# A change to a kernel

A Trainium2 kernel in raw Bass. Each change is traced through the code before it is run; then its result is given, and at the end why.

## The inputs

From the reference program:

~~~python
D_MODEL = 1024
BATCH = 1
SEQ = 256
DEPTH = 2
N_A_LAYERS = DEPTH // 2
N_B_LAYERS = DEPTH - N_A_LAYERS
EPS = 1e-6
NEG_INF = -1e30
GDN_QK_HEADS = 8
GDN_V_HEADS = 16
GDN_HEAD_DIM = 128
GDN_QK_DIM = GDN_QK_HEADS * GDN_HEAD_DIM
GDN_V_DIM = GDN_V_HEADS * GDN_HEAD_DIM
GDN_CONV_DIM = 2 * GDN_QK_DIM + GDN_V_DIM
GDN_IN_DIM = GDN_CONV_DIM + GDN_V_DIM + 2 * GDN_V_HEADS
GDN_CONV_WIDTH = 4
GDN_CHUNK = 64
SWA_Q_HEADS = 16
SWA_KV_HEADS = 4
SWA_GROUP = SWA_Q_HEADS // SWA_KV_HEADS
SWA_HEAD_DIM = 64
SWA_WINDOW = 128
SWA_BLOCK = 128
REL_BUCKETS = 32
REL_MAX_DISTANCE = 128
D_FF = 2816
FFN_CONV_WIDTH = 3
DEPTH_2 = 1
CHUNK = 64
Q_BLOCK = 128
GLA_HEADS = 4
GLA_DK = 128
GLA_DV = 256
GLA_LOWRANK = 16
GLA_GATE_TEMP = 16.0
MLA_HEADS = 8
MLA_Q_LORA = 384
MLA_KV_LORA = 256
MLA_NOPE = 128
MLA_ROPE = 64
MLA_V = 128
ROPE_THETA = 10000.0
D_FF_2 = ((8 * D_MODEL // 3 + 255) // 256) * 256
NORM_EPS = 1e-6
D_IN = sum(IN_SPLITS)
GLA_WIDTH = GLA_HEADS * GLA_DV
def setup_inputs(seed=0):
    out = dict(first_inputs(seed))
    for name, value in second_inputs(seed + 1).items():
        if name != "x":
            out[name + "_2"] = value
    return out
def setup_inputs(seed=0):
    import zlib
    import numpy as np
    out = dict(_drawn_inputs(seed))
    spreads = {}
    factors = {'kv_norm_w': 6.245,
     'b_norm_w': 8.0,
     'b_sinks': 15.092,
     'gla_norm_2': 27.816,
     'q_norm_2': 8.0,
     'kv_norm_2': 8.0,
     'b_gate_2': 8.0,
     'post_mix_norm_2': 3.307,
     'pre_ffn_norm_2': 3.408,
     'post_ffn_norm_2': 49.477,
     'b_a2_2': 3.87}
    for name, (base, spread) in spreads.items():
        noise = np.random.default_rng([zlib.crc32(name.encode()), seed]).standard_normal(out[name].shape)
        drawn = base * np.exp(spread * noise) if base else spread * noise
        out[name] = jnp.asarray(drawn.astype(out[name].dtype))
    for name, factor in factors.items():
        out[name] = (out[name] * factor).astype(out[name].dtype)
    return out
~~~

## The kernel

This version passes the check below. Parts that the changes do not touch are left out, as marked.

~~~python
from contextlib import ExitStack
import numpy as np
import concourse.bass as bass
from concourse import mybir
F32 = mybir.dt.float32
F32R = mybir.dt.float32r
I32 = mybir.dt.int32
ALU = mybir.AluOpType
ACT = mybir.ActivationFunctionType
AX = mybir.AxisListType
P = 128
SEQ, NT = 256, 2
D, KD = 1024, 8
UNIT = 1024
RING = 6
EPS = 1e-6
BIG = 1e30
VH = 16
QKH = 8
HD = 128
FF, NF = 2816, 22
AH, AHD = 16, 64
LEVELS = 7
GH, GDV = 4, 256
MH = 8
QL, KVL = 384, 256
BANDX = 383
PLAN = [("ba", 1), ("qkv", 32), ("z", 16), ("wout", 16), ("ffn0", 3 * NF), ("kv", 4), ("wq", 8), ("wo", 8),
# ... lines 29 to 35 left out
UNITS = _n
COLS = [("a_norm", 8), ("ffn0_norm", 8), ("kv_norm", 8), ("b_norm", 8), ("ffn1_norm", 8),
# ... lines 38 to 44 left out
NCOLS = _n
TABS = [("ident", 128), ("buckets", 384), ("ones", 128), ("tri", 128), ("future", 128), ("levels", LEVELS * 64),
# ... lines 47 to 51 left out
NTABS = _n
class Named(dict):
    def __getattr__(self, name):
        return self[name]
def unit(k, i=0):
    return Named(u=k + RING * i, q=k // RING + i, s=k % RING,
                           first=isinstance(i, int) and k + RING * i < RING)
def build(nc, x, stream, cols, tabs, rows, w_a2, rel_table, positions, out, band_scratch):
    with ExitStack() as ctx:
        def sb(name, shape, dt=F32):
            return ctx.enter_context(nc.sbuf_tensor(name, shape, dt))
        def sem(name):
            return ctx.enter_context(nc.semaphore(name))
        def sems(stage, names):
            return Named(**{n: sem(f"{stage}_{n}") for n in names.split()})
# ... lines 67 to 81 left out
        AREA = 19100
# ... lines 83 to 92 left out
        ps = [ctx.enter_context(nc.psum_tensor(f"bank{b}", [P, 512], F32)) for b in range(8)]
        def tabv(name):
            n = dict(TABS)[name]
            return tab[:, TAB[name]:TAB[name] + n]
        def colv(name, i=0, step=1):
            c = COL[name] + i
            return col[:, c:c + 1] if isinstance(c, int) else col[:, bass.ds(c, 1)]
# ... lines 100 to 102 left out
        def load_unit(sp, n):
            if not n.first:
                sp.wait_ge(lo_ready, n.u - RING + 1)
            src = stream[n.u] if isinstance(n.u, int) else stream[bass.ds(n.u, 1)].rearrange("a p c -> p (a c)")
            sp.dma_start(raw[:, n.s, :], src).then_inc(landed[n.s], 16)
        def round_unit(act, n):
            act.wait_ge(landed[n.s], 16 * n.q + 16)
            if not n.first:
                act.wait_ge(unit_done, n.u - RING + 1)
            act.activation(whi[:, n.s, :], raw[:, n.s, :], ACT.Copy).then_inc(hi_ready, 1)
        def rest_of_unit(pool, n):
            pool.wait_ge(hi_ready, n.u + 1)
            pool.tensor_tensor(wlo[:, n.s, :], raw[:, n.s, :], whi[:, n.s, :].bitcast(F32),
                               ALU.subtract).then_inc(lo_ready, 1)
        def refill(act, n):
            k = n if isinstance(n, Named) else unit(n)
            if isinstance(k.u, int) and k.u + RING >= UNITS:
                return
            round_unit(act, Named(u=k.u + RING, q=k.q + 1, s=k.s, first=False))
        def three(out_ap, a_hi, a_lo, b_hi, b_lo, start, stop):
            nc.tensor.matmul(out_ap, a_hi, b_hi, start=start, stop=False)
            nc.tensor.matmul(out_ap, a_hi, b_lo, start=False, stop=False)
            return nc.tensor.matmul(out_ap, a_lo, b_hi, start=False, stop=stop)
# ... lines 126 to 137 left out
        def tokens_still(pe, n, banks, slots, width, ah, al, first, last, halves_first=False):
            pe.wait_ge(lo_ready, n.u + 1)
            halves = len(banks[0])
            order = [(t, h) for t in range(NT) for h in range(halves)]
            if halves_first:
                order = [(t, h) for h in range(halves) for t in range(NT)]
            for t, h in order:
                tok = slice(t * P, t * P + P)
                for i, k in enumerate(slots):
                    w0 = (i * halves + h) * width
                    w = slice(w0, w0 + width)
                    mm = three(banks[t][h], ah[:, k, tok], al[:, k, tok], whi[:, n.s, w],
                               wlo[:, n.s, w], first and i == 0, last and i == len(slots) - 1)
            mm.then_inc(unit_done, 1)
        def chain(eng, name):
            s, n = sem(name), [0]
            def link(ins):
                n[0] += 1
                ins.then_inc(s, 1)
                eng.wait_ge(s, n[0])
            return link
# ... lines 159 to 161 left out
        def inverse_root(dve, y, w, n, eps, tmp):
            dve_link(dve.tensor_scalar(w, w, 1.0 / n, eps, ALU.mult, ALU.add))
            dve_link(dve.tensor_scalar(y.bitcast(I32), w.bitcast(I32), -0.5, float(0x5F3759DF), ALU.mult, ALU.add))
            for _ in range(3):
                dve_link(dve.tensor_tensor(tmp, y, w, ALU.mult))
                dve_link(dve.scalar_tensor_tensor(tmp, tmp, -0.5, y, ALU.mult, ALU.mult))
                dve_link(dve.scalar_tensor_tensor(y, tmp, 1.5, y, ALU.add, ALU.mult))
        def inverse_root_of_one(dve, y, w, n, eps, tmp):
            dve_link(dve.tensor_scalar(w, w, -0.5 / n, -0.5 * eps, ALU.mult, ALU.add))
            dve_link(dve.tensor_scalar(y.bitcast(I32), w.bitcast(I32), -0.5,
                                       float(0x5F3759DF - 0x400000 - 0x40000000), ALU.mult, ALU.add))
            for _ in range(3):
                dve_link(dve.scalar_tensor_tensor(tmp, w, y, y, ALU.mult, ALU.mult))
                dve_link(dve.scalar_tensor_tensor(y, tmp, 1.5, y, ALU.add, ALU.mult))
        TURNS = {"a": [("a_norm", 0)], "ffn0": [("ffn0_norm", 0)], "b": [("kv_norm", 0), ("b_norm", 8)],
                 "attn": [(None, 0)], "ffn1": [("ffn1_norm", 0)], "mix": [("pre_mix", 0)],
                 "gla": [("gla_norm", 0)], "mla": [(None, 8)], "mixed": [(None, 0)],
                 "ffn2": [("pre_ffn", 0)]}
        TR = sems("turn", "ready turned hi lo")
        TB, _i, _c = {}, 0, 0
        for _k, _v in TURNS.items():
            _c += 8 * len(_v)
            TB[_k] = Named(ready=4 * _i, halves_first=_k in ("attn", "gla", "mla", "mixed"), turned=4 * _i, split=_c - 8 * len(_v), done=_c)
            _i += 1
        def weight_of(name, k):
            return 1.0 if name is None else colv(name, k % 2 if name == "gla_norm" else k)
        def keep_clock(pe, bank, n):
            for _ in range(n // 4):
                pe.matmul(bank[:], ident, tab[:, 0:512], start=True, stop=True)
            for _ in range(n % 4):
                pe.matmul(bank[:, 0:P], ident, ident, start=True, stop=True)
        def turn_pe(pe, key, src, before=0, between=0, after=0):
            b = TB[key]
            keep_clock(pe, ps[7], before)
            order = [(t, pair) for t in range(NT) for pair in range(4)]
            if b.halves_first:
                order = [(t, pair) for pair in range(4) for t in range(NT)]
            for i, (t, pair) in enumerate(order):
                half = pair // 2
                if i == 4:
                    keep_clock(pe, ps[3], between)
                if pair % 2 == 0:
                    pe.wait_ge(TR.ready, b.ready + 1 + (2 * half + t if b.halves_first else 2 * t + half))
                for k in (2 * pair, 2 * pair + 1):
                    c = k % 2 * SEQ + t * P
                    mm = pe.transpose(ps[4 + pair][:, c:c + P], src[:, t, k * P:k * P + P], ident)
                if t == NT - 1:
                    mm.then_inc(TR.turned, 1)
            keep_clock(pe, ps[3], after)
        def split_of(key, copy=0):
            n = len(TURNS[key])
            return lambda k: TB[key].split + 2 * n * (k // 2) + 2 * copy + k % 2 + 1
        def turn_act(act, key):
            for pair in range(4):
                act.wait_ge(TR.turned, TB[key].turned + pair + 1)
                for name, slot in TURNS[key]:
                    for k in (2 * pair, 2 * pair + 1):
                        act.activation(xhi[:, slot + k, :], ps[4 + pair][:, k % 2 * SEQ:k % 2 * SEQ + SEQ],
                                       ACT.Copy, scale=weight_of(name, k)).then_inc(TR.hi, 1)
# ... lines 221 to 230 left out
        NORMS = {k: i for i, k in enumerate(["a", "ffn0", "b", "ffn1", "final", "mix", "post_mix",
                                             "ffn2", "post_ffn"])}
        squares, rescaled = sem("squares"), sem("rescaled")
        HALVES = [(t, h, slice(h * 512, h * 512 + 512)) for t in range(NT) for h in range(2)]
        def norm_act(act, key, ready, value, src=None):
            for i, (t, h, cols) in enumerate(HALVES):
                st = 8 * NORMS[key] + i
                act.wait_ge(ready, value(t, h))
                act.activation(scr[:, t, cols], src[t][h] if src else resid[:, t, cols], ACT.Square,
                               accum_out=stat[:, st:st + 1]).then_inc(squares, 1)
# ... lines 241 to 258 left out
        FS = {f: sems(f"ffn{f}", "first tap conv silu act hi lo resid") for f in range(3)}
# ... lines 260 to 262 left out
        ACC = [[ps[0][:], ps[1][:]], [ps[2][:], ps[3][:]]]
        def ffn_unit(f, j, i, what):
            b = BASE[f"ffn{f}"]
            if what == "down":
                return unit(b + 3 * j + 4 if j < NF - 1 else b + 3 * NF - 1, i)
            half = 0 if what == "gate" else 1
            return unit(b + half if j == 0 else b + 3 * j - 1 + half, i)
# ... lines 270 to 272 left out
            def up(j, i, reused):
                for half, what in enumerate(("gate", "val")):
                    if reused:
                        pe.wait_ge(bank_free, per_tile * (j - 2) + 2 * per_tile * i + (half + 1 if conv else 1))
                    weights_still(pe, ffn_unit(f, j, i, what), [ps[4 + j % 2 * 2 + half][:, 0:SEQ]], KD, 0,
                                  None if reused or j or half else split_of(f"ffn{f}"))
            def down(j, i, first=False, last=False):
                pe.wait_ge(s.lo, j + 2 * i + 1)
                p = j % 2
                tokens_still(pe, ffn_unit(f, j, i, "down"), ACC, [0], 512, fhi[:, p:p + 1, :],
                             flo[:, p:p + 1, :], first, last)
# ... lines 284 to 361 left out
        def add_residual(dve, last_unit, done):
            dve.wait_ge(unit_done, last_unit + 1)
            for t in range(NT):
                for h in range(2):
                    r = resid[:, t, h * 512:h * 512 + 512]
                    dve.tensor_tensor(r, r, ACC[t][h], ALU.add).then_inc(done, 1)
        CV = sems("qkv", "first tap conv silu square turned copied_v copied_k")
        GT = sems("gate", "copied ba exp absx logs g beta cum cum_copied")
# ... lines 370 to 389 left out
        Z = carve(_groups, 2, NT * 512)[0]
        gsc = sb("gsc", [P, 18 * 32])
        def gs(i, heads=16):
            return gsc[:, i * 32:i * 32 + 32].rearrange("p (t h) -> p t h", t=NT)
        BETA, G, GC, EGC, NEGC, DEC, RK, NK, BRK, RK2B, RKDEC, ROQ, SSQ, TMP, TMP2, OSS, ORS, NGC = range(18)
        def gates_copy(act):
            act.wait_ge(unit_done, BASE["ba"] + 1)
            act.activation(cba[0:32, :], ps[0][0:32, 0:SEQ], ACT.Copy).then_inc(GT.copied, 1)
            refill(act, BASE["ba"])
# ... lines 399 to 489 left out
            def copy_v(b):
                dve.wait_ge(CV.turned, b + 1)
                dve.tensor_copy(V[:, :, (b - 16) * P:(b - 15) * P],
                                ps[4 + b % 3][:, 0:SEQ].rearrange("p (t c) -> p t c", t=NT)).then_inc(CV.copied_v, 1)
# ... lines 494 to 518 left out
        DN = sems("delta", "setup decay mat init prod masked tpm updated flipped tt r1 vn1p vn1 o1p s1p s1 kqs r2 "
                  "vn2p vn2 o2p o squares normed cleared gated z_silu turned hi lo resid exps")
        XB_, YB_ = ((ps[0], ps[2]), (ps[4], ps[6])), ((ps[1], ps[3]), (ps[5], ps[7]))
        BOTH = [(m, t) for m in range(2) for t in range(NT)]
        def by_head(i, t, g):
            c = i * 32 + t * 16 + 4 * g
            return gsc[:, c:c + 4].unsqueeze(2).broadcast_to([P, 4, P])
        def scalar(i, t, h):
            c = i * 32 + t * 16 + h
            return gsc[:, c:c + 1]
        def heads(bank, n=P):
            return bank[:, 0:4 * n].rearrange("p (h c) -> p h c", h=4)
        def blocks(flat, s, half):
            return flat.rearrange("p (n two s) -> p n two s", two=2, s=s)[:, :, half, :]
        def flat(buf):
            return buf.rearrange("p h c -> p (h c)")
        def group_cols(x, t, g):
            return x[:, t, g * 512:g * 512 + 512].rearrange("p (h c) -> p h c", h=4)
        def slot_of(k):
            return (k + 8) % 16
        def delta_pe(pe):
            pe.wait_ge(CV.copied_v, 16)
            def flip(p, lv, i):
                m, t = BOTH[i]
                for h in range(4):
                    mm = pe.transpose(YB_[m][t][:, h * P:h * P + P], bufs[m][t].T[:, h, :], ident)
                mm.then_inc(DN.flipped, 1)
# ... lines 546 to 691 left out
            def refill_pair(pair):
                for k in (2 * pair, 2 * pair + 1):
                    refill(act, BASE["wout"] + k)
# ... lines 695 to 728 left out
            def pairs(i):
                return gs(i).rearrange("p t (h r) -> p t h r", r=2)
            def shared(i, q=0):
                return gs(i)[:, :, 8 * q:8 * q + 8].unsqueeze(3).broadcast_to([P, NT, 8, 2])
# ... lines 733 to 766 left out
                        else:
                            product = flat(b.Pm)
                            dve.wait_ge(DN.masked, p * LEVELS * 4 + i + 1)
                        left = blocks(flat(b.T), s, 0)
                        dve.tensor_tensor(left, left, blocks(product, s, 0), ALU.subtract).then_inc(DN.updated, 1)
                    if 1 <= lv <= 4:
                        m, t = BOTH[lv - 1]
                        v = group_cols(V, t, 2 * p + m)
                        dve.tensor_tensor(v, v, by_head(TMP, t, 2 * p + m), ALU.mult).then_inc(DN.r1, 1)
                for m, (b0, b1) in enumerate(bufs):
                    g = 2 * p + m
                    dve.wait_ge(DN.vn1p, g + 1)
                    dve_link(dve.tensor_tensor(b0.Pm, heads(XB_[m][0]), by_head(BRK, 0, g), ALU.mult))
                    dve.tensor_tensor(b0.T, b0.Pm, by_head(RKDEC, 0, g), ALU.mult).then_inc(DN.vn1, 1)
                for m, (b0, b1) in enumerate(bufs):
                    g = 2 * p + m
                    dve.wait_ge(DN.kqs, g + 1)
                    dve_link(dve.tensor_tensor(b1.Pm, heads(XB_[m][1]), by_head(NEGC, 1, g), ALU.mult))
                    dve.wait_ge(DN.r1, 4 * p + 4)
                    dve.tensor_tensor(b1.M, group_cols(V, 1, g), b1.Pm, ALU.add).then_inc(DN.r2, 1)
                    dve.wait_ge(DN.r2, g + 1)
                    dve_link(dve.tensor_tensor(b1.Pm, heads(YB_[m][1]), by_head(EGC, 1, g), ALU.mult))
                for m in range(2):
                    g = 2 * p + m
                    dve.wait_ge(DN.o1p, g + 1)
                    dve.tensor_tensor(group_cols(V, 0, g), heads(XB_[m][0]), by_head(ROQ, 0, g),
                                      ALU.mult).then_inc(DN.o, 1)
                for m, (b0, b1) in enumerate(bufs):
                    g = 2 * p + m
                    dve.wait_ge(DN.vn2p, g + 1)
                    dve.tensor_tensor(b0.T, heads(YB_[m][0]), by_head(BRK, 1, g), ALU.mult).then_inc(DN.vn2, 1)
                for m, (b0, b1) in enumerate(bufs):
                    g = 2 * p + m
                    dve.wait_ge(DN.o2p, g + 1)
                    dve_link(dve.tensor_tensor(b1.Pm, heads(XB_[m][1]), b1.Pm, ALU.add))
                    dve.tensor_tensor(group_cols(V, 1, g), b1.Pm, by_head(ROQ, 1, g), ALU.mult).then_inc(DN.o, 1)
            dve.wait_ge(DN.squares, 32)
            inverse_root(dve, gsc[:, ORS * 32:ORS * 32 + 32], gsc[:, OSS * 32:OSS * 32 + 32], HD, EPS, root_tmp[:])
            for c in range(4):
                for t in range(NT):
                    v = group_cols(V, t, c)
                    dve.tensor_tensor(v, v, by_head(ORS, t, c), ALU.mult).then_inc(DN.normed, 1)
            def split(pair):
                dve.wait_ge(DN.hi, pair + 1)
                s = slot_of(2 * pair)
                dve.scalar_tensor_tensor(xlo[:, s:s + 2, :].rearrange("p a b -> p (a b)"),
                                         ps[4 + pair % 4][:], colv("out_norm"),
                                         xhi[:, s:s + 2, :].rearrange("p a b -> p (a b)").bitcast(F32),
                                         ALU.mult, ALU.subtract).then_inc(DN.lo, 1)
            for c in range(4):
                for t in range(NT):
                    dve.wait_ge(DN.z_silu, 2 * c + t + 1)
                    dve.wait_ge(DN.normed, 2 * c + t + 1)
                    v = group_cols(V, t, c)
                    dve.tensor_tensor(v, v, Z[:, c % 2, t * 512:t * 512 + 512].rearrange("p (h c) -> p h c", h=4),
                                      ALU.mult).then_inc(DN.gated, 1)
                if c in (1, 2):
                    split(2 * c - 2)
                    split(2 * c - 1)
            for pair in range(4, 8):
                split(pair)
            add_residual(dve, BASE["wout"] + 15, DN.resid)
        AT = sems("attn", "scores maxed exps turned copied outs sunk total inverse")
        bias_, _o = carve(0, AH, SEQ)
        QT, _o = carve(_o, 8, SEQ)
        KT, _o = carve(_o, 2, SEQ)
        VN = carve(_o, NT, 4 * P)[0].rearrange("p t (g c) -> p t g c", g=4)
        _o += NT * 4 * P
        swa = Named(heads=AH, width=AHD, share=2, base=0, AO=carve(8192, NT, D)[0])
        swa["S"], _o = carve(12288, 3, 384)
        swa["PT"], _o = carve(_o, 2, 384)
        row_b_a2, _o = carve(15872, 512)
        row_final, _o = carve(_o, D)
        PARTS = (slice(0, P), slice(P, 384))
        att_stat = sb("att_stat", [P, 4 * 32])
        def att(i, n):
            return att_stat[:, i * 32:i * 32 + 2 * n].rearrange("p (h t) -> p h t", t=NT)
        def attention_pe(pe, a, scores, v):
            n, b = a.heads, a.base
            for j in range(n + 2):
                if j < n:
                    if j >= 2:
                        pe.wait_ge(AT.maxed, b + j - 1)
                    scores(j, ps[4 + j % 2]).then_inc(AT.scores, 1)
                h = j - 1
                if 0 <= h < n:
                    pe.wait_ge(AT.exps, b + h + 1)
                    if h >= 2:
                        pe.wait_ge(AT.copied, b + h - 1)
                    for c in range(3):
                        mm = pe.transpose(ps[6 + h % 2][:, c * P:c * P + P], a.S[:, h % 3, c * P:c * P + P], ident)
                    mm.then_inc(AT.turned, 1)
                h = j - 2
                if h >= 0:
                    pe.wait_ge(AT.copied, b + h + 1)
                    pt, c = a.PT[:, h % 2, :], h // a.share * P
                    o = [ACC[t][c // 512][:, c % 512:c % 512 + P] for t in range(NT)]
                    first, last = h % a.share == 0, h % a.share == a.share - 1
                    pe.matmul(o[0], pt[:, 0:P], v(h, 0), start=first, stop=last)
                    pe.matmul(o[1], pt[:, P:SEQ], v(h, 0), start=first, stop=False)
                    pe.matmul(o[1], pt[:, SEQ:384], v(h, 1), start=False, stop=last).then_inc(AT.outs, 1)
        def attention_act(act, a, extra):
            n, b = a.heads, a.base
            for j in range(n + 1):
                if j < n:
                    act.wait_ge(AT.maxed, b + j + 1)
                    for t in range(NT):
                        ins = act.activation(a.S[:, j % 3, PARTS[t]], a.S[:, j % 3, PARTS[t]], ACT.Exp,
                                             bias=att(0, n)[:, j, t:t + 1], accum_out=att(1, n)[:, j, t:t + 1])
                    ins.then_inc(AT.exps, 1)
                h = j - 1
                if h >= 0:
                    act.wait_ge(AT.turned, b + h + 1)
                    if h >= 2:
                        act.wait_ge(AT.outs, b + h - 1)
                    act.activation(a.PT[:, h % 2, :], ps[6 + h % 2][:, 0:384], ACT.Copy).then_inc(AT.copied, 1)
                if j == n // 2 + 1:
                    extra(0)
            extra(1)
        def attention_dve(dve, a, bias, least, extra):
            n, b = a.heads, a.base
            for j in range(n):
                dve.wait_ge(AT.scores, b + j + 1)
                if j >= 3:
                    dve.wait_ge(AT.turned, b + j - 2)
                for t in range(NT):
                    ins = dve.tensor_tensor_reduce(a.S[:, j % 3, PARTS[t]], ps[4 + j % 2][:, PARTS[t]], bias(j, t),
                                                   1.0, least(j), ALU.add, ALU.max,
                                                   accum_out=att(2, n)[:, j, t:t + 1])
                dve_link(ins)
                dve.tensor_scalar(att(0, n)[:, j, :], att(2, n)[:, j, :], -1.0, None, ALU.mult).then_inc(AT.maxed, 1)
                if j == n // 2 + 2:
                    attention_finish(dve, a, extra, 0)
            attention_finish(dve, a, extra, 1)
        def attention_finish(dve, a, extra, half):
            n, b, hs = a.heads, a.base, a.heads // 2
            own = slice(half * hs, half * hs + hs)
            dve.wait_ge(AT.exps, b + hs * (half + 1))
            extra(half)
            dve_link(dve.reciprocal(att(3, n)[:, own, :], att(1, n)[:, own, :]))
            dve.wait_ge(AT.outs, b + hs * (half + 1))
            for t in range(NT):
                dve.tensor_tensor(
                    a.AO[:, t, half * 512:half * 512 + 512].rearrange("p (h c) -> p h c", h=hs),
                    ACC[t][half].rearrange("p (h c) -> p h c", h=hs),
                    att(3, n)[:, own, t:t + 1].broadcast_to([P, hs, a.width]), ALU.mult).then_inc(TR.ready, 1)
        SW = sems("swa", "bias row_final row_b cleared copied resid")
        def swa_load(act):
            act.wait_ge(IN.band_out, 16)
            skewed = bass.AP(tensor=band_scratch.tensor, offset=band_scratch.offset + P - 1,
                             ap=[[BANDX, P], [P * 384, AH], [1, SEQ]])
            act.dma_start(bias_, skewed).then_inc(SW.bias, 16)
            act.dma_start(posi, positions.broadcast_to([P, SEQ])).then_inc(IN.pos, 16)
            act.dma_start(row_final, rows["final"].broadcast_to([P, D])).then_inc(SW.row_final, 16)
            act.dma_start(row_b_a2, rows["b_a2"].broadcast_to([P, 512])).then_inc(SW.row_b, 16)
        def swa_pe(pe):
            for b in range(2):
                weights_still(pe, unit(BASE["kv"] + b), [ps[b][:, 0:SEQ]], KD, 0, None if b else split_of("b"))
            for k in range(2):
                tokens_still(pe, unit(BASE["kv"] + 2 + k), [[ps[4][:, 0:SEQ]], [ps[5][:, 0:SEQ]]],
                             [4 * k + i for i in range(4)], SEQ, xhi, xlo, k == 0, k == 1)
            pe.wait_ge(TR.lo, TB["b"].done)
            for b in range(8):
                if b >= 2:
                    pe.wait_ge(SW.copied, b + 1 if b >= 4 else b - 1)
                weights_still(pe, unit(BASE["wq"] + b), [ps[(2 + b) % 4][:, 0:SEQ]], KD, 8)
            def scores(j, bank):
                half = slice(j % 2 * AHD, j % 2 * AHD + AHD)
                q, k = QT[half, j // 2, :], KT[half, j // 8, :]
                pe.matmul(bank[:, 0:P], q[:, 0:P], k[:, 0:P], start=True, stop=True)
                return pe.matmul(bank[:, P:384], q[:, P:SEQ], k, start=True, stop=True)
            def v(j, t):
                return VN[:, t, j // 8 * 2 + j % 2, :]
            pe.wait_ge(SW.copied, 12)
            attention_pe(pe, swa, scores, v)
            turn_pe(pe, "attn", swa.AO)
            for k in range(KD):
                pe.wait_ge(TR.lo, split_of("attn")(k))
                tokens_still(pe, unit(BASE["wo"] + k), ACC, [k], 512, xhi, xlo, k == 0, k == KD - 1)
        def swa_act(act):
            def copy(last, dst, bank, scale=1.0):
                act.wait_ge(unit_done, last + 1)
                act.activation(dst, ps[bank][:, 0:SEQ], ACT.Copy, scale=scale).then_inc(SW.copied, 1)
            for b in range(2):
                copy(BASE["kv"] + b, KT[:, b, :], b)
                refill(act, BASE["kv"] + b)
            refill(act, BASE["kv"] + 2)
            for t in range(NT):
                act.wait_ge(unit_done, BASE["kv"] + 4)
                act.wait_ge(SW.cleared, 1)
                for half in range(2):
                    ins = act.activation(
                        VN[:, t].rearrange("p (g two) c -> p g two c", two=2)[:, :, half, half * AHD:half * AHD + AHD],
                        ps[4 + t][:, 0:SEQ].rearrange("p (g two c) -> p g two c", g=2, two=2)[:, :, half, :], ACT.Copy)
                ins.then_inc(SW.copied, 1)
            refill(act, BASE["kv"] + 3)
            for b in range(8):
                copy(BASE["wq"] + b, QT[:, b, :], (2 + b) % 4, AHD ** -0.5)
                refill(act, BASE["wq"] + b)
            def sink_exps(half):
                own = att(2, AH)[:, half * 8:half * 8 + 8, :]
                act.wait_ge(AT.sunk, half + 1)
                act.activation(own, own, ACT.Exp).then_inc(AT.total, 1)
            attention_act(act, swa, sink_exps)
            turn_act(act, "attn")
            for k in range(KD):
                refill(act, BASE["wo"] + k)
        def swa_clear(dve):
            dve.memset(VN, 0.0).then_inc(SW.cleared, 1)
        def swa_dve(dve):
            sinks = small[:, 32:48]
            dve.wait_ge(SW.bias, 16)
            def sink_terms(half):
                own = slice(half * 8, half * 8 + 8)
                dve.tensor_tensor(att(2, AH)[:, own, :], att(0, AH)[:, own, :],
                                  sinks[:, own].unsqueeze(2).broadcast_to([P, 8, NT]), ALU.add).then_inc(AT.sunk, 1)
                dve.wait_ge(AT.total, half + 1)
                sums = att(1, AH)[:, own, :]
                dve_link(dve.tensor_tensor(sums, sums, att(2, AH)[:, own, :], ALU.add))
            attention_dve(dve, swa, lambda j, t: bias_[:, j, (P, 0)[t]:SEQ], lambda j: sinks[:, j:j + 1], sink_terms)
            turn_dve(dve, "attn")
            add_residual(dve, BASE["wo"] + KD - 1, SW.resid)
        MX = sems("mix", "w_a2 row_gate row_post row_ffn copied la_made la_x la_ln la suffix decays kdec "
                  "c_squares c_ready c_turned c_hi c_lo gates_in sigmoid kv state o o_squares up_copied "
                  "rope_made roped ya_used")
        GV, _o = carve(0, NT, D)
        GK, _o = carve(_o, NT, 512)
        GQT, _o = carve(_o, GH, SEQ)
        LA, _s1 = carve(_o, NT, 512)
        ST, _o = carve(_o, 2, GH * GDV)
        GG, _o = carve(_o, NT, D)
        GA, _o = carve(_o, NT, D)
        GB, _o = carve(_o, NT, D)
        OG, _t = carve(_o, NT, D)
        LT, _t = carve(_o, NT, 512)
        LX, _t = carve(_t, NT, 512)
        CQ, _o = carve(_t, NT, QL)
        CKV, _o = carve(_o, NT, KVL)
        XB, _o = carve(_o, SEQ)
        QN, _t = carve(0, MH, SEQ)
        KN, _t = carve(_t, MH, SEQ)
        VM, _t = carve(_t, NT, D)
        row_post, _t = carve(14336, D)
        row_ffn, _t = carve(_t, D)
        QP, _t = carve(16384, 4, SEQ)
        W_A2, _t = carve(17408, 512)
        KP, _t = carve(17920, SEQ)
        mla = Named(heads=MH, width=P, share=1, base=AH, S=swa.S, PT=swa.PT, AO=carve(6144, NT, D)[0])
        DC = att_stat[:, 0:16]
        OSQ, CSQ = att_stat[:, 32:48], att_stat[:, 64:72]
        CHUNKS = ("gk0", "gv0", "gv1", "gg0", "gg1", "gates0", "gates1", "gates2", "gates3")
        def block2_pe(pe):
            turn_pe(pe, "mix", scr, 50, 4, 4)
            for k in range(4):
                pe.wait_ge(TR.lo, split_of("mix")(2 * k + 1))
                tokens_still(pe, unit(BASE["cq"] + k), [[ps[t][:, 0:QL]] for t in range(NT)], [2 * k, 2 * k + 1],
                             QL, xhi, xlo, k == 0, k == 3)
            for k in range(2):
                tokens_still(pe, unit(BASE["ckv"] + k), [[ps[2 + t][:, 0:KVL]] for t in range(NT)],
                             [4 * k + i for i in range(4)], KVL, xhi, xlo, k == 0, k == 1)
            weights_still(pe, unit(BASE["x"]), [ps[4][:, 0:SEQ]], KD, 0)
            for h in range(GH):
                if h == 3:
                    pe.wait_ge(MX.copied, 5)
                weights_still(pe, unit(BASE["gq"] + h), [ps[(5, 6, 7, 4)[h]][:, 0:SEQ]], KD, 0)
            pe.wait_ge(MX.w_a2, 16)
            pe.wait_ge(MX.copied, 7)
            for t in range(NT):
                mm = pe.matmul(ps[5 + t][:], XB[0:16, t * P:t * P + P], W_A2[0:16, :], start=True, stop=True)
            mm.then_inc(MX.la_made, 1)
            for c, name in enumerate(CHUNKS):
                pair = c % 2 * 2
                if c <= 6:
                    pe.wait_ge(MX.copied, (2, 4, 11, 13, 15, 17, 19)[c])
                else:
                    pe.wait_ge(MX.gates_in, 2 * (c - 6))
                for k in range(4):
                    tokens_still(pe, unit(BASE[name[:-1]] + int(name[-1]) * 4 + k), [[ps[pair][:]], [ps[pair + 1][:]]],
                                 [2 * k, 2 * k + 1], 512, xhi, xlo, k == 0, k == 3)
                if c == 0:
                    pe.wait_ge(MX.la, 1)
                    pe.wait_ge(MX.copied, 8)
                    for t in range(NT):
                        pe.matmul(ps[5 + t][:], tabv("later"), LA[:, t, :], start=True, stop=True)
                        for h in range(GH):
                            i = (t * GH + h) * 2
                            mm = pe.matmul(ps[7][:, i:i + 2], LA[:, t, h * P:h * P + P],
                                           col[:, COL["chunk_of"]:COL["chunk_of"] + 2], start=True, stop=True)
                    mm.then_inc(MX.suffix, 1)
                if c == 3:
                    pe.wait_ge(MX.c_ready, 1)
                    pe.wait_ge(MX.decays, 2)
                    pe.wait_ge(MX.copied, 9)
                    for bank, src, ks in ((4, CQ, (0, 1)), (5, CQ, (2,)), (6, CKV, (0, 1))):
                        for i, k in enumerate(ks):
                            for t in range(NT):
                                mm = pe.transpose(ps[bank][:, i * SEQ + t * P:i * SEQ + t * P + P],
                                                  src[:, t, k * P:k * P + P], ident)
                        mm.then_inc(MX.c_turned, 1)
            pe.wait_ge(MX.c_lo, 5)
            pe.wait_ge(MX.kdec, 1)
            pe.wait_ge(MX.gates_in, 8)
            for c in range(2 * NT + 1):
                if c < 2 * NT:
                    t, half = c // 2, slice(c % 2 * 64, c % 2 * 64 + 64)
                    if c >= 2:
                        pe.wait_ge(MX.state, c - 1)
                    for h in range(GH):
                        mm = pe.matmul(ps[4 + c % 2 * 2 + h // 2][:, h % 2 * GDV:h % 2 * GDV + GDV],
                                       GK[half, t, h * P:h * P + P], GV[half, t, h * GDV:h * GDV + GDV],
                                       start=True, stop=True)
                    mm.then_inc(MX.kv, 1)
                c -= 1
                if c >= 0:
                    t, half = c // 2, slice(c % 2 * 64, c % 2 * 64 + 64)
                    pe.wait_ge(MX.state, c + 1)
                    for h in range(GH):
                        mm = pe.matmul(ACC[t][h // 2][half, h % 2 * GDV:h % 2 * GDV + GDV],
                                       GQT[:, h, c * 64:c * 64 + 64], ST[:, c % 2, h * GDV:h * GDV + GDV],
                                       start=True, stop=True)
                    mm.then_inc(MX.o, 1)
            for i in range(6):
                if i >= 4:
                    pe.wait_ge(MX.up_copied, i - 3)
                b = ps[4 + i % 4]
                weights_still(pe, unit(BASE["uq"] + i), [b[:, 0:SEQ], b[:, SEQ:512]], 3, 8)
            for i in range(2):
                pe.wait_ge(MX.up_copied, 4 + 2 * i)
                banks = (ps[6], ps[7]) if i == 0 else (ps[4], ps[5])
                weights_still(pe, unit(BASE["kn"] + i), [b[:, c:c + SEQ] for b in banks for c in (0, SEQ)], 2, 11)
            pe.wait_ge(TR.ready, TB["gla"].ready + 4)
            for i in range(2):
                tokens_still(pe, unit(BASE["vm"] + i), ACC, [11 + i], 512, xhi, xlo, i == 0, i == 1)
            pe.wait_ge(MX.up_copied, 10)
            turn_pe(pe, "gla", OG)
            pe.wait_ge(MX.up_copied, 14)
            for k in range(KD):
                pe.wait_ge(TR.lo, split_of("gla")(k))
                tokens_still(pe, unit(BASE["ogla"] + k), ACC, [k], 512, xhi, xlo, k == 0, k == KD - 1)
                if k == 2:
                    pe.wait_ge(TR.lo, TB["gla"].done)
                    for i in range(2):
                        pe.matmul(ps[4 + i][:], tabv("swap"), QP[:, 2 * i:2 * i + 2, :], start=True, stop=True)
                    pe.matmul(ps[6][:, 0:SEQ], tabv("dup")[64:P, :], XB[64:P, :], start=True, stop=True)
                    pe.matmul(ps[6][:, SEQ:512], tabv("dup_swap")[64:P, :], XB[64:P, :], start=True,
                              stop=True).then_inc(MX.rope_made, 1)
            pe.wait_ge(MX.roped, 1)
            def scores(h, bank):
                half = slice(h % 2 * 64, h % 2 * 64 + 64)
                for q, keys, cols in ((slice(0, P), slice(0, P), slice(0, P)),
                                      (slice(P, SEQ), slice(0, SEQ), slice(P, 384))):
                    pe.matmul(bank[:, cols], QN[:, h, q], KN[:, h, keys], start=True, stop=False)
                    mm = pe.matmul(bank[:, cols], QP[half, h // 2, q], KP[half, keys], start=False, stop=True)
                return mm
            pe.wait_ge(MX.ya_used, 4)
            attention_pe(pe, mla, scores, lambda h, t: VM[:, t, h * P:h * P + P])
            turn_pe(pe, "mla", mla.AO)
            for k in range(KD):
                pe.wait_ge(TR.lo, split_of("mla")(k))
                tokens_still(pe, unit(BASE["omla"] + k), ACC, [8 + k], 512, xhi, xlo, k == 0, k == KD - 1,
                             halves_first=True)
            turn_pe(pe, "mixed", GA)
            for k in range(KD):
                pe.wait_ge(TR.lo, split_of("mixed")(k))
                tokens_still(pe, unit(BASE["w2"] + k), ACC, [k], 512, xhi, xlo, k == 0, k == KD - 1)
            turn_pe(pe, "ffn2", scr, 50, 4, 4)
            ffn_pe(pe, 2, False)
        def block2_act(act):
            def copy(last, dst, bank, func=ACT.Copy, scale=1.0, done=MX.copied):
                act.wait_ge(unit_done, last + 1)
                act.activation(dst, bank, func, scale=scale).then_inc(done, 1)
            act.wait_ge(FS[1].resid, 1)
            act.dma_start(W_A2[0:16, :], w_a2).then_inc(MX.w_a2, 16)
            norm_act(act, "final", FS[1].resid, lambda t, h: 2 * t + h + 1)
            norm_act(act, "mix", rescaled, lambda t, h: 2 * t + h + 1)
            turn_act(act, "mix")
            act.dma_start(scr[:].rearrange("p t c -> p (t c)"),
                          rows["b_gate"].broadcast_to([P, 2 * D])).then_inc(MX.row_gate, 16)
            for name, n, dst, b0, width in (("cq", 4, CQ, 0, QL), ("ckv", 2, CKV, 2, KVL)):
                for k in range(n - 1):
                    refill(act, BASE[name] + k)
                for t in range(NT):
                    copy(BASE[name] + n - 1, dst[:, t, :], ps[b0 + t][:, 0:width])
                refill(act, BASE[name] + n - 1)
            copy(BASE["x"], XB, ps[4][:, 0:SEQ])
            refill(act, BASE["x"])
            for h in range(GH):
                copy(BASE["gq"] + h, GQT[:, h, :], ps[(5, 6, 7, 4)[h]][:, 0:SEQ], scale=float(P) ** -0.5)
                refill(act, BASE["gq"] + h)
            act.wait_ge(MX.copied, 4)
            for i, (src, width) in enumerate(((CQ, QL), (CKV, KVL))):
                for t in range(NT):
                    act.activation(LX[:, t, 0:width], src[:, t, :], ACT.Square,
                                   accum_out=CSQ[:, 2 * i + t:2 * i + t + 1]).then_inc(MX.c_squares, 1)
                act.wait_ge(MX.c_squares, 2 * i + 2)
            act.wait_ge(MX.la_x, 1)
            act_link(act.activation(LT, LA, ACT.Abs))
            act_link(act.activation(LT, LT, ACT.Exp, scale=-1.0))
            act.activation(LT, LT, ACT.Ln, bias=ones[:, 0:1]).then_inc(MX.la_ln, 1)
            def chunk(c):
                name = CHUNKS[c]
                last = BASE[name[:-1]] + int(name[-1]) * 4 + 3
                for k in range(3, 0, -1):
                    refill(act, last - k)
                half = int(name[-1]) * 512
                dst, func = {"gk": (GK, ACT.Copy), "gv": (GV, ACT.Copy), "gg": (GG, ACT.Silu)}.get(name[:-1], (None, None))
                if dst is not None:
                    for t in range(NT):
                        copy(last, dst[:, t, half:half + 512], ps[c % 2 * 2 + t][:], func)
                refill(act, last)
            chunk(0)
            act.wait_ge(MX.suffix, 1)
            for t in range(NT):
                ins = act.activation(LX[:, t, :], ps[5 + t][:], ACT.Exp, scale=1.0 / 16.0)
            ins.then_inc(MX.decays, 1)
            act.activation(DC, ps[7][:, 0:16], ACT.Exp, scale=1.0 / 16.0).then_inc(MX.decays, 1)
            chunk(1)
            chunk(2)
            chunk(3)
            i = 0
            for n, (bank, name, ks, slot) in enumerate(((4, "q_norm", (0, 1), 8), (5, "q_norm", (2,), 10),
                                                        (6, "kv2_norm", (0, 1), 11))):
                act.wait_ge(MX.c_turned, n + 1)
                for i, k in enumerate(ks):
                    act.activation(xhi[:, slot + i, :], ps[bank][:, i * SEQ:i * SEQ + SEQ], ACT.Copy,
                                   scale=colv(name, k)).then_inc(MX.c_hi, 1)
            for c in range(4, 9):
                chunk(c)
            act.wait_ge(MX.gates_in, 8)
            for g in (GA, GB):
                act.activation(g, g, ACT.Sigmoid).then_inc(MX.sigmoid, 1)
            for h in range(NT * GH):
                if h % GH == 0:
                    act.wait_ge(MX.o, 2 * (h // GH) + 2)
                t, q = h // GH, h % GH
                act.activation(scr[:, t, q * GDV:q * GDV + GDV], ACC[t][q // 2][:, q % 2 * GDV:q % 2 * GDV + GDV],
                               ACT.Square, accum_out=OSQ[:, h:h + 1]).then_inc(MX.o_squares, 1)
            for i in range(6):
                dst = QN[:, 2 * i:2 * i + 2, :] if i < 4 else QP[:, 2 * i - 8:2 * i - 6, :]
                copy(BASE["uq"] + i, dst, ps[4 + i % 4][:].rearrange("p (a b) -> p a b", a=2), scale=192.0 ** -0.5, done=MX.up_copied)
                refill(act, BASE["uq"] + i)
            for i in range(4):
                copy(BASE["kn"] + i // 2, KN[:, 2 * i:2 * i + 2, :],
                     ps[(6, 7, 4, 5)[i]][:].rearrange("p (a b) -> p a b", a=2), done=MX.up_copied)
                if i % 2:
                    refill(act, BASE["kn"] + i // 2)
            refill(act, BASE["vm"])
            for i in range(4):
                copy(BASE["vm"] + 1, VM[:, i // 2, i % 2 * 512:i % 2 * 512 + 512], ACC[i // 2][i % 2], done=MX.up_copied)
            refill(act, BASE["vm"] + 1)
            turn_act(act, "gla")
            for k in range(KD):
                refill(act, BASE["ogla"] + k)
            act.wait_ge(MX.rope_made, 1)
            act.dma_start(row_post, rows["post_mix"].broadcast_to([P, D])).then_inc(MX.row_post, 16)
            act.dma_start(row_ffn, rows["post_ffn"].broadcast_to([P, D])).then_inc(MX.row_ffn, 16)
            attention_act(act, mla, lambda half: None)
            turn_act(act, "mla")
            for k in range(KD):
                refill(act, BASE["omla"] + k)
            turn_act(act, "mixed")
            for k in range(KD):
                refill(act, BASE["w2"] + k)
            norm_act(act, "post_mix", unit_done, lambda t, h: BASE["ffn2"], ACC)
            norm_act(act, "ffn2", rescaled, lambda t, h: 5 + 2 * t + h)
            turn_act(act, "ffn2")
            ffn_act(act, 2, False)
            norm_act(act, "post_ffn", unit_done, lambda t, h: UNITS, ACC)
        def block2_dve(dve):
            dve.wait_ge(SW.row_final, 16)
            norm_dve(dve, "final", row_final)
            norm_dve(dve, "mix")
            turn_dve(dve, "mix")
            dve.wait_ge(MX.la_made, 1)
            dve.wait_ge(SW.row_b, 16)
            for t in range(NT):
                ins = dve.tensor_tensor(LA[:, t, :], ps[5 + t][:], row_b_a2, ALU.add)
            ins.then_inc(MX.la_x, 1)
            dve.wait_ge(MX.la_ln, 1)
            dve.scalar_tensor_tensor(LA, LA, 0.0, LT, ALU.min, ALU.subtract).then_inc(MX.la, 1)
            dve.wait_ge(MX.c_squares, 4)
            for i, (src, width) in enumerate(((CQ, QL), (CKV, KVL))):
                ss, r = CSQ[:, 2 * i:2 * i + 2], CSQ[:, 4 + 2 * i:6 + 2 * i]
                inverse_root(dve, r, ss, width, EPS, root_tmp[:, 0:2])
                for t in range(NT):
                    ins = dve.tensor_scalar(src[:, t, :], src[:, t, :], r[:, t:t + 1], None, ALU.mult)
            ins.then_inc(MX.c_ready, 1)
            dve.wait_ge(MX.decays, 1)
            dve.wait_ge(MX.copied, 11)
            dve.tensor_tensor(GK, GK, LX, ALU.mult).then_inc(MX.kdec, 1)
            n = 0
            for bank, name, ks, slot in ((4, "q_norm", (0, 1), 8), (5, "q_norm", (2,), 10), (6, "kv2_norm", (0, 1), 11)):
                n += len(ks)
                dve.wait_ge(MX.c_hi, n)
                for i, k in enumerate(ks):
                    dve.scalar_tensor_tensor(xlo[:, slot + i, :], ps[bank][:, i * SEQ:i * SEQ + SEQ], colv(name, k),
                                             xhi[:, slot + i, :].bitcast(F32), ALU.mult, ALU.subtract).then_inc(MX.c_lo, 1)
            dve.wait_ge(MX.row_gate, 16)
            for c in range(4):
                dve.wait_ge(unit_done, BASE["gates"] + 4 * c + 4)
                for t in range(NT):
                    dve.tensor_tensor((GA, GB)[c // 2][:, t, c % 2 * 512:c % 2 * 512 + 512],
                                      ps[(c + 1) % 2 * 2 + t][:], scr[:, c // 2, c % 2 * 512:c % 2 * 512 + 512],
                                      ALU.add).then_inc(MX.gates_in, 1)
            dve.wait_ge(MX.decays, 2)
            for c in range(2 * NT):
                dve.wait_ge(MX.kv, c + 1)
                if c >= 2:
                    dve.wait_ge(MX.o, c - 1)
                if c:
                    dve.wait_ge(MX.state, c)
                for h in range(GH):
                    new, old = (ST[:, i % 2, h * GDV:h * GDV + GDV] for i in (c, c + 1))
                    kv = ps[4 + c % 2 * 2 + h // 2][:, h % 2 * GDV:h % 2 * GDV + GDV]
                    i = (c // 2 * GH + h) * 2 + c % 2
                    if c == 0:
                        ins = dve.tensor_copy(new, kv)
                    else:
                        ins = dve.scalar_tensor_tensor(new, old, DC[:, i:i + 1], kv, ALU.mult, ALU.add)
                ins.then_inc(MX.state, 1)
            dve.wait_ge(MX.o_squares, 8)
            inverse_root(dve, OSQ[:, 8:16], OSQ[:, 0:8], GDV, EPS, root_tmp[:, 0:8])
            for half in range(2):
                for t in range(NT):
                    i = 8 + t * GH + half * 2
                    o = OG[:, t, half * 512:half * 512 + 512]
                    dve_link(dve.tensor_tensor(o.rearrange("p (h c) -> p h c", h=2),
                                               ACC[t][half].rearrange("p (h c) -> p h c", h=2),
                                               OSQ[:, i:i + 2].unsqueeze(2).broadcast_to([P, 2, GDV]), ALU.mult))
                    dve.tensor_tensor(o, o, GG[:, t, half * 512:half * 512 + 512], ALU.mult).then_inc(TR.ready, 1)
            turn_dve(dve, "gla")
            dve.wait_ge(MX.rope_made, 1)
            dve.wait_ge(IN.rope, 1)
            dve.wait_ge(IN.sin, 2)
            part = scr[:, 0, :].rearrange("p (a b) -> p a b", a=4)
            kpart = scr[:, 1, 0:SEQ]
            for i in range(2):
# ... lines 1304 to 1312 left out
            for t in range(NT):
                for half in range(2):
                    g = GA[:, t, half * 512:half * 512 + 512]
                    dve.tensor_tensor(g, g, ACC[t][half], ALU.mult).then_inc(MX.ya_used, 1)
            mask = tabv("chunk_mask")
            attention_dve(dve, mla, lambda h, t: mask[:, PARTS[t]], lambda h: -BIG, lambda half: None)
            turn_dve(dve, "mla")
            dve.wait_ge(unit_done, BASE["omla"] + KD)
            dve.wait_ge(MX.ya_used, 4)
            for half in range(2):
                for t in range(NT):
                    a, b = (g[:, t, half * 512:half * 512 + 512] for g in (GA, GB))
                    dve_link(dve.tensor_tensor(b, b, ACC[t][half], ALU.mult))
                    dve.tensor_tensor(a, a, b, ALU.add).then_inc(TR.ready, 1)
            turn_dve(dve, "mixed")
            dve.wait_ge(MX.row_post, 16)
            norm_dve(dve, "post_mix", row_post, ACC)
# ... lines 1330 to 1334 left out
        IN = sems("in", "tabs ident cols small pos rel x0 x1 band_ps band band_out sin scaled rope angle")
# ... lines 1336 to 1340 left out
        def load_x(sp):
            sp.dma_start(resid[:, 0, :], x[0:P, :]).then_inc(IN.x0, 16)
            sp.dma_start(resid[:, 1, :], x[P:SEQ, :]).then_inc(IN.x1, 16)
        def load_parameters(act):
            act.dma_start(tab[:, 0:512], tabs[:, 0:512]).then_inc(IN.ident, 16)
            act.dma_start(col[:], cols).then_inc(IN.cols, 16)
            act.dma_start(rel[0:32, :], rel_table).then_inc(IN.rel, 16)
            act.dma_start(small[:], rows["small"].broadcast_to([P, 48])).then_inc(IN.small, 16)
        def band_out(act):
            act.wait_ge(IN.band, 1)
            act.dma_start(band_scratch, band[0:16, :].unsqueeze(1).broadcast_to([16, P, 384])).then_inc(IN.band_out, 16)
        def rope_act(act):
            for n, dst in enumerate((sinT, cosT)):
                act.wait_ge(IN.angle, n + 1)
                act.activation(dst[:], dst[:], ACT.Sin).then_inc(IN.sin, 1)
        def start_pe(pe):
            pe.wait_ge(IN.ident, 16)
            pe.wait_ge(IN.rel, 16)
            pe.wait_ge(IN.scaled, 1)
            pe.matmul(ps[1][0:16, 0:BANDX], rel[0:33, :], tabv("buckets")[0:33, 0:BANDX], start=True,
                      stop=True).then_inc(IN.band_ps, 1)
        def start_dve(dve):
            dve.memset(rel[32:33, :], -BIG).then_inc(IN.scaled, 1)
            dve_link(dve.memset(band[0:16, :], 0.0))
            dve.wait_ge(IN.band_ps, 1)
            dve.tensor_copy(band[0:16, 0:BANDX], ps[1][0:16, 0:BANDX]).then_inc(IN.band, 1)
            dve.wait_ge(IN.cols, 16)
# ... lines 1368 to 1439 left out
        def _(pe):
            start_pe(pe)
            turn_pe(pe, "a", scr, 0, 4, 4)
            qkv_pe(pe)
            delta_pe(pe)
            turn_pe(pe, "ffn0", scr, 24, 4, 4)
            ffn_pe(pe, 0, True)
            turn_pe(pe, "b", scr, 24, 4, 4)
            swa_pe(pe)
            turn_pe(pe, "ffn1", scr, 24, 4, 4)
            ffn_pe(pe, 1, True)
            block2_pe(pe)
# ... lines 1452 to 1472 left out
def t5_buckets(dist):
    n = np.maximum(dist, 0)
    nf = np.maximum(n, 1).astype(np.float32)
    scale = np.float32(np.log(128 / 16))
    large = 16 + (np.log(nf / np.float32(16)) / scale * np.float32(16)).astype(np.int32)
    return np.where(n < 16, n, np.minimum(large, 31))
# ... lines 1479 to 1497 left out
def still(w, blocks_per_unit=1, pad_to=UNIT):
    kt, nb = w.shape[0] // P, w.shape[1] // P
    u = w.reshape(kt, P, nb // blocks_per_unit, blocks_per_unit, P).transpose(2, 1, 3, 0, 4)
    u = u.reshape(u.shape[0], P, -1)
    return np.pad(u, ((0, 0), (0, 0), (0, pad_to - u.shape[2])))
def moving(w, kts, width):
    kt, nc_ = w.shape[0] // P, w.shape[1] // width
    u = w.reshape(kt // kts, kts, P, nc_, width).transpose(3, 0, 2, 1, 4).reshape(-1, P, kts * width)
    return np.pad(u, ((0, 0), (0, 0), (0, UNIT - u.shape[2])))
def ffn_units(up_gate, up_val, down):
    g, v, d = still(up_gate), still(up_val), moving(down, 1, D)
    order = [g[0], v[0], g[1], v[1], d[0]]
    for j in range(2, NF):
        order += [g[j], v[j], d[j - 1]]
    return np.stack(order + [d[NF - 1]])
# ... lines 1513 to 1545 left out
    def by_partition(v):
        return v.reshape(-1, P).T
# ... lines 1548 to 1572 left out
def kernel(**inputs):
# ... lines 1574 to 1577 left out
    ap = {k: nc.dram_tensor(k, v.shape, mybir.dt.from_np(v.dtype), kind="ExternalInput").ap()
          for k, v in arrays.items()}
    out = nc.dram_tensor("out_0", (SEQ, D), F32, kind="ExternalOutput").ap()
    band_scratch = nc.dram_tensor("band_scratch", (AH, P, 384), F32).ap()
# ... lines 1582 to 1587 left out
~~~

## The check

Each version is built for the chip and then run in the instruction-level simulator with its race detector on. The run must end, and the outputs must be finite and agree with the reference within bounds. A version can fail by a data race, a semaphore race, a deadlock, NaN or inf, wrong values, a read of memory that it has not written, or a refusal by the build. The simulator fills memory that was never written with NaN and refuses most reads of bytes that still belong to an earlier tile.

## Change 1, to the kernel above

~~~diff
--- before.py
+++ after.py
@@ -939,7 +939,7 @@
                 return VN[:, t, j // 8 * 2 + j % 2, :]
             pe.wait_ge(SW.copied, 12)
             attention_pe(pe, swa, scores, v)
-            turn_pe(pe, "attn", swa.AO)
+            turn_pe(pe, "attn", swa.AO, 4, 2, 0)
             for k in range(KD):
                 pe.wait_ge(TR.lo, split_of("attn")(k))
                 tokens_still(pe, unit(BASE["wo"] + k), ACC, [k], 512, xhi, xlo, k == 0, k == KD - 1)
@@ -1120,12 +1120,12 @@
                 return mm
             pe.wait_ge(MX.ya_used, 4)
             attention_pe(pe, mla, scores, lambda h, t: VM[:, t, h * P:h * P + P])
-            turn_pe(pe, "mla", mla.AO)
+            turn_pe(pe, "mla", mla.AO, 4, 2, 0)
             for k in range(KD):
                 pe.wait_ge(TR.lo, split_of("mla")(k))
                 tokens_still(pe, unit(BASE["omla"] + k), ACC, [8 + k], 512, xhi, xlo, k == 0, k == KD - 1,
                              halves_first=True)
-            turn_pe(pe, "mixed", GA)
+            turn_pe(pe, "mixed", GA, 10, 4, 4)
             for k in range(KD):
                 pe.wait_ge(TR.lo, split_of("mixed")(k))
                 tokens_still(pe, unit(BASE["w2"] + k), ACC, [k], 512, xhi, xlo, k == 0, k == KD - 1)
~~~

### Trace

1. The diff, hunk by hunk.
   - Hunk 1: `turn_pe(pe, "attn", swa.AO, 4, 2, 0)`, so before=4, between=2, after=0. It touches `ps[7]` and `ps[3]`.
   - Hunk 2, first line: `"mla"` gets 4, 2, 0, on the same banks.
   - Hunk 2, second line: `"mixed"` gets 10, 4, 4, on the same banks.
   - No semaphore, shape or SBUF buffer changes. Only TensorE matmuls of `ident` by `tab` are added.

2. The added instructions. `keep_clock(pe, bank, n)` issues `n // 4` matmuls into `bank[:]` and `n % 4` into `bank[:, 0:P]`, each with start=True and stop=True.
   - n=4 gives one 512-column matmul.
   - n=2 gives two 128-column matmuls.
   - n=10 gives two wide and two narrow.
   - Each output is F32 and fits one 2 KiB bank. `tab[:, 0:512]` is loaded under `IN.ident`, which `start_pe` waits for. The operands are legal and written.

3. The `before` matmul of "attn" into `ps[7]`. Does ScalarE still read that bank? Its last reader in attention is head 15, `ps[6 + h % 2]`, copied to `a.PT` with `AT.copied`. `attention_pe` at j=17 has h=15 and does `pe.wait_ge(AT.copied, b + h + 1)` = 16 before its final matmuls. The copy is therefore complete, and this place closes. For "mla", h=7 also lies in `ps[7]`, and the same line waits for 16+8 = 24.

4. The `before` matmuls of "mixed" into `ps[7]`. The "mla" turn put pair 3 there, and `turn_act` reads it. Before `omla` unit 7, PE waits `split_of("mla")(7)` on `TR.lo`, the low half of the last pair. The body of `turn_dve` is left out. The low part is the remainder against `xhi`, so its count should follow the hi write; nothing printed speaks against that.

5. The `between` matmuls of "attn". TURNS places attn at index 3, so `ready` = 12, and `halves_first` is true. The order is pair-major:
   - i=0 (t0, pair 0) waits 12+1+0 = 13.
   - i=1 (t1, pair 0) waits 14.
   - i=2 and i=3 are pair 1 and do not wait.
   - i=4 (t0, pair 2) runs `keep_clock(ps[3], 2)` first and only then waits for 15.
   - i=5 waits for 16.

   PE thus writes `ps[3][:, 0:128]` knowing only `TR.ready` >= 14.

6. Who uses `ps[3]` then? `ACC = [[ps[0], ps[1]], [ps[2], ps[3]]]`, so `ps[3]` is `ACC[1][1]`: token tile 1, heads 8 to 15. In `attention_finish` half 0 (run at j=10), t=0 and t=1 read `ps[0]` and `ps[2]` and raise ready to 13 and 14. Half 1 reads `ACC[0][1]` = `ps[1]` for 15, then `ACC[1][1]` = `ps[3]` for 16. The read of `ps[3]` completes at 16, while the PE write is released at 14.

7. Does some other wait order the two? DVE's half 1 waits `AT.outs` 16, which orders the real outputs before the read but says nothing of a later PE write. PE's `AT.maxed`, `AT.exps` and `AT.copied` waits all concern work before that read, and `TR.ready` is the only signal after it. Half 0's two increments can be present long before, so PE can reach i=4 while DVE is still in `sink_terms`, the reciprocal or the `ps[1]` read. The write and the read are unordered, on the same columns. The Trainium skill's PSUM page says a TensorE write and a VectorE read of one bank and quadrant at once raise a collision.

8. "mla": index 7, ready=28. The i=4 write needs only 30, while `ACC[1][1]` is read for 32. The same gap exists. "mixed": ready=32. The i=4 write covers all 512 columns of `ps[3]` after 34, while DVE's `dve.tensor_tensor(b, b, ACC[t][half], ALU.mult)` for half 1, t=1 precedes 36. The same gap again.

9. Why the earlier uses differ: "a", "ffn0", "b", "ffn1", "mix" and "ffn2" have `halves_first` false and turn normalised rows. The ones that turn an ACC evacuation are the three changed here. The `after` matmul of "mixed" comes past wait 36, so the ACC reads are done, and `w2` restarts the bank with start at k=0. That one closes.

10. Weighing. The first fault met is the "attn" `between` write to `ps[3]` against the DVE read of `ACC[1][1]`. It is unordered on every schedule. If the write lands first, heads 8 and 9 of the second tile would also be wrong, but the race detector should report the unordered pair first. The forecast is a data race.

Verdict before the run: it fails with a data race (chance of passing: 3 in 100).

### Result

The version failed with a data race.

~~~text
PsumBankConflict: PSUM bank conflict (core 0): DVE READ(bank3) and the earlier PE WRITE(bank3) both use PSUM bank 3, partitions 0-31, and nothing orders them: the earlier instruction is PE instruction #3914 and engine DVE is only synchronized with PE instructions through #3903.
Prior Instruction I-5568 :  PE Matmult out=[dt.float32@bank3_set:[[512, 128], [1, 128]]] in=[dt.float32@tab_set:[[2240, 128], [1, 128]], dt.float32@tab_set:[[2240, 128], [1, 128]]] start_tensor_calc=True stop_tensor_calc=True tile_size=(128, 128) tile_position=(0, 0) 
Current Instruction I-9107 : DVE TensorTensor out=[dt.float32@area_set+9728:[[19100, 128], [1, 512]]] in=[dt.float32@bank3_set:[[512, 128], [1, 512]], dt.float32@att_stat_set+113:[[128, 128], [2, 8], [0, 64]]] op=AluOpType.mult  update:S[turn_ready]++1
~~~

## Trying a fix

Steps 5 to 7 found it: the 128-column PE write I-5568 is the `between` write. DVE's I-9107 writes area offset 9728 = 8192 + 1024 + 512, token tile 1, half 1 of `AO`, from `ACC[1][1]`. Pair-major turns need another bank, and `ps[7]` is free until pair 3.

~~~diff
--- before.py
+++ after.py
@@ -200,5 +200,5 @@
                 half = pair // 2
                 if i == 4:
-                    keep_clock(pe, ps[3], between)
+                    keep_clock(pe, ps[7] if b.halves_first else ps[3], between)
                 if pair % 2 == 0:
                     pe.wait_ge(TR.ready, b.ready + 1 + (2 * half + t if b.halves_first else 2 * t + half))
~~~

At i == 4 of a pair-major turn, PE has written only `ps[4]` and `ps[5]`; `before` already uses `ps[7]`, and pair 3 overwrites all its columns later in queue order. "attn", "mla" and "mixed" are all covered; tile-major turns keep `ps[3]`. No count or space changes. The remaining risk is the "mixed" use of `ps[7]`, resting on the left-out `turn_dve`, whose lo step likely follows the hi read. Chance of passing: 93 in 100.

The patched version passed the check.

The run confirms that `ps[7]` serves `between` in all three changed turns together, in the simulator only; the patched version was not run on a chip. The patch cures the fault, adds no wait and gives up no part of the change. "pair-major turns need another bank" is too strong: the write could stay in `ps[3]` if it came after the wait for 16 in "attn", 32 in "mla" and 36 in "mixed". Free `ps[7]` in "mixed" rests partly on left-out `turn_dve`, as the forecast says.

## Why change 1 failed

The rule is that accesses by two engines to one PSUM bank and quadrant must be ordered, and that a write which replaces values still to be read must come after their last read. It comes from the message and from the Trainium skill's PSUM page, on two engines in one bank and quadrant. The fault is real on a chip: overlap raises a collision and can spoil the read, and a write landing first replaces attention outputs. Before the change, the three turns took the default `between=0`.

The trace in hindsight. Steps 5 to 7 decided it, and they hold.

Step 9 has a false statement: "The ones that turn an ACC evacuation are the three changed here." A fourth exists: `turn_pe(pe, "gla", OG)`, whose OG is made from `ACC[t][half]`; it is in `halves_first` and is unchanged. The verdict does not rest on it.

Step 4 rests on the left-out `turn_dve`; that the patched version keeps `before` 10 for "mixed" and passes settles that doubt for the checker only. The races of step 8 in "mla" and "mixed" were never reported by a run, which stopped at "attn"; the patched version has neither.

To carry over. When filler matmuls are added into a PSUM bank, find the accesses of other engines to the same bank and quadrant and check that each is ordered with the filler. For a value that the filler overwrites, the semaphore value PE has already waited for at that point must cover its last read, not just an earlier half's.
